# A change to a kernel

A Trainium2 kernel in raw Bass. Each change is traced through the code before it is run; then its result is given, and at the end why.

## The inputs

From the reference program:

~~~python
D_MODEL = 2048
BATCH = 1
SEQ = 256
DEPTH = 2
CHUNK = 64
EPS = 1e-6
M_HEADS = 8
M_DV = D_MODEL // 2 // M_HEADS
M_DK = M_DV // 2
M_CONV = 4
G_HEADS = 4
G_DV = D_MODEL // 2 // G_HEADS
G_DK = G_DV // 2
G_RANK = 16
G_TAU = 16.0
S5_GROUP = 16
S5_GROUPS = D_MODEL // S5_GROUP
S5_STATE = 64
D_FF = ((8 * D_MODEL) // 3 + 127) // 128 * 128
FFN_CONV = 3
M_QK = M_HEADS * M_DK
M_V = M_HEADS * M_DV
G_QK = G_HEADS * G_DK
G_V = G_HEADS * G_DV
SPLITS = (M_QK, M_QK, M_V, M_V, M_HEADS, M_HEADS, G_QK, G_QK, G_V, G_V, G_RANK)
SPLIT_IDX = tuple(np.cumsum(SPLITS)[:-1].tolist())
IN_WIDTH = sum(SPLITS)
MIX_WIDTH = M_V + G_V
N_EVEN = (DEPTH + 1) // 2
N_ODD = DEPTH // 2
kernel_name = "hybrid_mlstm_gla_s5_streaming_encoder"
~~~

The reference program's inputs, by name, type and shape:

~~~text
x: float32 [1, 256, 2048]
norm_mix: float32 [2, 2048]
norm_ffn: float32 [2, 2048]
ffn_w_up: float32 [2, 2048, 11008]
ffn_conv_w: float32 [2, 3, 11008]
ffn_conv_b: float32 [2, 11008]
ffn_w_down: float32 [2, 5504, 2048]
norm_final: float32 [2048]
w_in: float32 [1, 2048, 6176]
m_conv_w: float32 [1, 4, 1024]
m_conv_b: float32 [1, 1024]
m_b_igate: float32 [1, 8]
m_b_fgate: float32 [1, 8]
m_head_norm: float32 [1, 1024]
g_w_gate: float32 [1, 16, 512]
g_b_gate: float32 [1, 512]
g_head_norm: float32 [1, 1024]
w_out: float32 [1, 2048, 2048]
s5_lambda_re: float32 [1, 128, 64]
s5_lambda_im: float32 [1, 128, 64]
s5_log_dt: float32 [1, 128]
s5_b_re: float32 [1, 128, 64, 16]
s5_b_im: float32 [1, 128, 64, 16]
s5_c_re: float32 [1, 128, 16, 64]
s5_c_im: float32 [1, 128, 16, 64]
s5_d: float32 [1, 2048]
s5_w_glu: float32 [1, 2048, 2048]
s5_b_glu: float32 [1, 2048]
~~~

## The kernel

This version passes the check below. Parts that the changes do not touch are left out, as marked.

~~~python
import math
from contextlib import ExitStack, contextmanager
import concourse.bass as bass
from concourse import mybir
P = 128
D = 2048
L = 256
KT = D // P
FF = ((8 * D) // 3 + P - 1) // P * P
FT = FF // P
EPS = 1e-6
M_HEADS, M_DV, M_DK = 8, 128, 64
G_HEADS, G_DV, G_DK, G_RANK, G_TAU = 4, 256, 128, 16, 16.0
HEADS = M_HEADS + G_HEADS
G_ROW = 32
ROWS = G_ROW + HEADS
S5_P, S5_N = 16, 64
S5_G = D // S5_P
PAIRS = S5_G // 2
T5 = 4
# ... lines 21 to 27 stand in the diff
RING = 4
LEAD = 2
LEAD_DN = 3
DOWN_BLOCKS = [8, 7, 7, 7, 7, 7]
ROT_FREE = 19
XA = 8
IN_TILES = 49
B_IN, B_OUT = 0, 2 * IN_TILES
B_UP0 = B_OUT + 2 * KT
B_DN0 = B_UP0 + 4 * FT
B_GLU = B_DN0 + 6 * KT
B_UP1 = B_GLU + 2 * KT
B_DN1 = B_UP1 + 4 * FT
B_END = B_DN1 + 6 * KT
V_GROUPS, V_BLOCKS = 4, 8
Q_OUT = IN_TILES - KT
Q_UP0 = Q_OUT + KT
Q_DN0 = Q_UP0 + 2 * FT
Q_GLU = Q_DN0 + KT
Q_UP1 = Q_GLU + KT
Q_DN1 = Q_UP1 + 2 * FT
N_UP0 = Q_OUT - 1
N_GLU = N_UP0 + 2 * FT
N_UP1 = N_GLU + KT
COLS = {}
_at = 0
for _name, _n in (("g_mix0", KT), ("g_ffn0", KT), ("g_mix1", KT), ("g_ffn1", KT), ("g_final", KT),
                  ("up0", FT * 8), ("up1", FT * 8), ("mconv", 8 * 5), ("b_i", 1), ("b_f", 1),
                  ("b_g", G_HEADS), ("g_mhead", M_HEADS), ("g_ghead", 2 * G_HEADS), ("s5_d", KT),
                  ("b_glu", KT), ("gqk_scale", 2 * G_HEADS),
                  ("inv_dv", 1), ("eps_row", 1), ("one", 1), ("eps", 1)):
    COLS[_name] = _at
    _at += _n
NCOLS = _at
class Chain:
    def __init__(self, eng, sem):
        self.eng, self.sem, self.n, self.off = eng, sem, 0, 0
    def __call__(self, ins):
        self.n += 1
        ins.then_inc(self.sem, 1)
# ... lines 68 to 76 left out
def hybrid_encoder(nc, t, out):
    f32, f32r, i32, u32 = mybir.dt.float32, mybir.dt.float32r, mybir.dt.int32, mybir.dt.uint32
    ACT, ALU = mybir.ActivationFunctionType, mybir.AluOpType
    V, A, G, TE = nc.vector, nc.scalar, nc.gpsimd, nc.tensor
    MUL, ADD, SUB, MAX, MIN = ALU.mult, ALU.add, ALU.subtract, ALU.max, ALU.min
    ctx = ExitStack()
    with ctx:
        def sem(name):
            return ctx.enter_context(nc.semaphore(name))
# ... lines 86 to 112 left out
        ones = sb("ones", [P, P])
        strip = sb("strip", [P, 2 * HEADS - 1])
        ssq = sb("ssq", [P, L])
        root_t, rstd_t = sb("root_t", [P, L // P]), sb("rstd_t", [P, L // P])
        sqt = sb("sqt", [P, L])
        rstd = sb("rstd", [P, L])
# ... lines 119 to 133 left out
        hb_glu = sb("hb_glu", [P, KT])
# ... lines 135 to 161 left out
        with ExitStack() as phase:
            fin_pad = ph("fin_pad", [P, XA, 2, L])
            fin = ph("fin", [P, KT, L])
# ... lines 165 to 167 left out
        pb = psum[2:8]
        def col(name, j=0, n=P):
            return par[0:n, COLS[name] + j:COLS[name] + j + 1]
        ones_l = ones[:, 0:1].broadcast_to([P, L])
# ... lines 172 to 181 left out
        dd, rss, rr = rstd[0:M_HEADS, :], sqt_root[0:ROWS, :], ssq[0:ROWS, :]
# ... lines 183 to 195 left out
        rr5 = rstd[:, 0:C5]
        def tiles(x, k0, k1):
            return x[:, k0:k1, :].rearrange("p k (j c) -> p j k c", j=T5)
# ... lines 199 to 210 left out
        tile_read = sem("tile_read")
        low_done, conv_new = sem("low_done"), sem("conv_new")
        gate_new, glu_new = sem("gate_new"), sem("glu_new")
        consts_ready, masks_ready = sem("consts_ready"), sem("masks_ready")
        act_chain, dve_chain, pool_chain = sem("act_chain"), sem("dve_chain"), sem("pool_chain")
        ssq_ready, norm_sum, norm_root = sem("ssq_ready"), sem("norm_sum"), sem("norm_root")
        last_square = sem("last_square")
        norm_diag, norm_wide = sem("norm_diag"), sem("norm_wide")
        xh_new, xl_new = sem("xh_new"), sem("xl_new")
        poly_new = sem("poly_new")
        gains_in, gl_new, qk_scaled, sum_scaled = sem("gains_in"), sem("gl_new"), sem("qk_scaled"), sem("sum_scaled")
        tanh_done = sem("tanh_done")
        qk_tap = sem("qk_tap")
        scaled_new, tap_new = sem("scaled_new"), sem("tap_new")
        a_new, ah_new, al_new = sem("a_new"), sem("ah_new"), sem("al_new")
        fin_gain = sem("fin_gain")
        fin_new, out_sem = sem("fin_new"), sem("out_sem")
        s5_kt_new, s5_kt_turned = sem("s5_kt_new"), sem("s5_kt_turned")
        s5_p_out, x_free = sem("s5_p_out"), sem("x_free")
        s5_dt_new, s5_cq_new = sem("s5_dt_new"), sem("s5_cq_new")
        s5_b_new, s5_pt_new, s5_bd_new = sem("s5_b_new"), sem("s5_pt_new"), sem("s5_bd_new")
        bc_full = [sem("bc_full0"), sem("bc_full1")]
        s5_dma_p, s5_dma_t = sem("s5_dma_p"), sem("s5_dma_t")
        s5_dma_c = [sem("s5_dma_c0"), sem("s5_dma_c1")]
        rot_new, rot_whole, rot_out = sem("rot_new"), sem("rot_whole"), sem("rot_out")
        z_done, neg2_new, ln_done, lf_new = sem("z_done"), sem("neg2_new"), sem("ln_done"), sem("lf_new")
        rows_new, em_new, a_turned, a_t_new = sem("rows_new"), sem("em_new"), sem("a_turned"), sem("a_t_new")
        v_staged, v_copied = sem("v_staged"), sem("v_copied")
        gla_x, gla_e, gla_qk = sem("gla_x"), sem("gla_e"), sem("gla_qk")
        gla_mm, gla_copied = sem("gla_mm"), sem("gla_copied")
        nm_bc, xe_new, e_new, e_masked = sem("nm_bc"), sem("xe_new"), sem("e_new"), sem("e_masked")
        s_done, st_new, num_done, num_read = sem("s_done"), sem("st_new"), sem("num_done"), sem("num_read")
        rows_done, dd_new, root_rows = sem("rows_done"), sem("dd_new"), sem("root_rows")
        rr_new, rr_bc = sem("rr_new"), sem("rr_bc")
        mix_new, mixh_new, mixl_new = sem("mix_new"), sem("mixh_new"), sem("mixl_new")
        dd_square, gated_new = sem("dd_square"), sem("gated_new")
        us_new, u_out, uk_new = sem("us_new"), sem("u_out"), sem("uk_new")
        u_in = [sem(f"u_in{x}") for x in range(KT // 2)]
        p_full, c_full, t_full, rot_full = ([sem(f"{x}_full{s}") for s in range(SLOTS)] for x in ("p", "c", "t", "rot"))
# ... lines 250 to 255 stand in the diff
        def place(b0, n, j):
            return (b0 + j) % RING, (b0 + j) // RING + 1, n // RING
        def act_split(a, b0, n, i, js):
            for j in js:
                s, first, per = place(b0, n, j)
                a.wait_ge(raw_full[s], 16 * first + 16 * per * i)
                if b0 + j >= RING or not isinstance(i, int):
                    a.wait_ge(block_used, b0 + j - RING + 1 + n * i)
                A.activation(hi[:, s, :], raw[:, s, :], ACT.Copy).then_inc(hi_done, 1)
        def dve_split(v, b0, n, i, js):
            for j in js:
                s, _, _ = place(b0, n, j)
                v.wait_ge(hi_done, b0 + j + 1 + n * i)
                V.tensor_tensor(lo[:, s, :], raw[:, s, :], hi[:, s, :].bitcast(f32),
                                SUB).then_inc(lo_done, 1)
        def pe_tile(p, b0, n, i, j0, q, q_i, blocks, x2, ready, step=None):
            bank = acc[q % 2]
            if q >= 2 or not isinstance(q_i, int):
                p.wait_ge(tile_read, q - 1 + q_i)
            k, total = 0, sum(blocks)
            for m, nk in enumerate(blocks):
                s, _, _ = place(b0, n, j0 + m)
                p.wait_ge(lo_done, b0 + j0 + m + 1 + n * i)
                ready(k + nk)
                for x in range(nk):
                    w = slice(x * P, x * P + P)
                    if step is not None:
                        step(k)
                    if k == 0:
                        TE.matmul(bank[:, :], hi[:, s, w], x2(k)[:, :, :], start=True, stop=False)
                        last = TE.matmul(bank[:, L:], lo[:, s, w], x2(k)[:, 0, :], start=False, stop=False)
                    else:
                        TE.matmul(bank[:, L:], lo[:, s, w], x2(k)[:, 0, :], start=False, stop=False)
                        last = TE.matmul(bank[:, :], hi[:, s, w], x2(k)[:, :, :], start=False,
                                         stop=k == total - 1)
                    k += 1
                last.then_inc(block_used, 1)
        def low_half(a, q, used, **kw):
            a.wait_ge(block_used, used)
            A.activation(lowt[:, q % 2, :], acc[q % 2][:, L:], ACT.Copy, **kw).then_inc(low_done, 1)
# ... lines 296 to 309 left out
        def pe_norm(p, n):
            p.wait_ge(ssq_ready, n - 1)
            p.wait_ge(last_square, n - 1 if n < 3 else n - 2)
            for x in range(L // P):
                TE.matmul(pb[5][:, x:x + 1], ssq[:, x * P:(x + 1) * P], ones[:, 0:1], start=True, stop=False)
                last = TE.matmul(pb[5][:, x:x + 1], sqt_root[:, x * P:(x + 1) * P], ones[:, 0:1], start=False, stop=True)
            last.then_inc(norm_sum, 1)
        def pe_norm_wide(p, n):
            p.wait_ge(norm_diag, n if n < 3 else n - 1)
            TE.matmul(pb[5][:, L:], ones[:, :], rstd[:, :], start=True, stop=True).then_inc(norm_wide, 1)
        def act_norm(a, n):
            a.wait_ge(norm_sum, n)
            A.activation(root_t[:, :], pb[5][:, 0:L // P], ACT.Sqrt, bias=col("eps"),
# ... lines 323 to 329 left out
        def dve_diag(v, chain, n):
            v.wait_ge(norm_root, n)
            chain(V.reciprocal(rstd_t[:, :], root_t[:, :]))
            for x in range(L // P):
                last = V.tensor_scalar(rstd[:, x * P:(x + 1) * P], ident[:, :], rstd_t[:, x:x + 1], None, MUL)
            last.then_inc(norm_diag, 1)
        def dve_spread(v, n):
            v.wait_ge(norm_wide, n if n < 3 else n - 1)
# ... lines 338 to 342 left out
        def gain_high(a, layer, k, done, value):
            a.wait_ge(done, value)
            A.activation(xh_of(layer)[:, bass.ds(k, 1), :], h[:, bass.ds(k, 1), :], ACT.Copy,
# ... lines 346 to 353 left out
        def _(sp):
            sp.dma_start(par[:, 0:KT], t["par"][:, 0:KT]).then_inc(gains_in, 16)
            def load_x(q):
                sp.dma_start(h[:, 4 * q:4 * q + 4, :], t["x"][:, 4 * q:4 * q + 4, :]).then_inc(x_in[q], 16)
            load_x(0)
            sp.dma_start(lam[:, :, :], t["lam"]).then_inc(s5_in, 16)
            def fetch(b0, n, i, j, src, width):
                s, _, _ = place(b0, n, j)
                if b0 + j >= RING or not isinstance(i, int):
                    sp.wait_ge(lo_done, b0 + j - RING + 1 + n * i)
                sp.dma_start(raw[:, s, 0:width], src).then_inc(raw_full[s], 16)
            def fetch_columns(name, b0, blocks, base=0):
# ... lines 366 to 368 left out
                with sp.Fori(1, blocks // 4) as i:
# ... lines 370 to 373 left out
            def fetch_down(name, b0, before=None, start=0):
                w = t[name]
                def pair(i):
                    for m in range(2):
# ... lines 378 to 381 left out
                        for j, nk in enumerate(DOWN_BLOCKS):
# ... lines 383 to 388 left out
                with sp.Fori(start, KT // 2) as i:
                    pair(i)
            def load_bc(i, s):
                kt = 2 * i + s
                if isinstance(i, int):
                    sp.wait_ge(x_free, 1)
                else:
                    sp.wait_ge(s5_kt_new, kt - 1)
                    sp.wait_ge(s5_pt_new, kt - 1)
                for part, name in enumerate(("s5_b", "s5_c")):
                    sp.dma_start(bc_in[:, s, part, :, :, :].rearrange("p m a n -> p (m a n)"),
# ... lines 400 to 407 left out
            sp.dma_start(par[:, KT:], t["par"][:, KT:]).then_inc(params_in, 16)
            sp.dma_start(wg, t["g_w_gate"]).then_inc(gate_in, 16)
# ... lines 410 to 416 left out
            def load_u(x):
                sp.wait_ge(u_out, 16 * (x + 1))
                sp.dma_start(uu[:, x // 2, :, x % 2 * 2:x % 2 * 2 + 2, :].rearrange("p m k c -> p m (k c)"),
                             u_dram[x, :, :].rearrange("(m x) (j n) -> (x j) m n", m=4, j=T5)).then_inc(u_in[x], 16)
            def load_p(kt):
                s = kt % SLOTS
                sp.wait_ge(s5_dma_p, 32 * (kt + 1))
                if kt >= SLOTS:
                    sp.wait_ge(x_done, kt - SLOTS + 1)
                sp.dma_start(p_op[:, s, :, :].rearrange("p x n -> p (x n)"), s5_p[kt, :, :]).then_inc(p_full[s], 16)
            def load_rot(kt):
                s = kt % SLOTS
                if kt >= SLOTS:
                    sp.wait_ge(xo_new, kt - SLOTS + 1)
                sp.dma_start(rot[:, s, :, :, :].rearrange("p a m c -> p a (m c)"),
                             s5_rot[kt, :, :, :]).then_inc(rot_full[s], 16)
            def load_t(kt):
                s = kt % SLOTS
                sp.wait_ge(s5_dma_t, 16 * (kt + 1))
                if kt >= SLOTS:
                    sp.wait_ge(y_done, kt - SLOTS + 1)
                sp.dma_start(t_op[:, s, :, :], s5_t[kt, :, :].rearrange("(m x) (j n) -> (x j) m n", m=4, j=T5)
                             ).then_inc(t_full[s], 16)
            def load_c(kt):
                s = kt % SLOTS
                sp.wait_ge(s5_dma_c[kt % 2], 16 * (kt // 2 + 1))
                if kt >= SLOTS:
                    sp.wait_ge(y_done, kt - SLOTS + 1)
                sp.dma_start(c_op[:, s, :, :].rearrange("p x n -> p (x n)"), s5_c[kt, :, :]).then_inc(c_full[s], 16)
            def freed(groups):
                sp.wait_ge(block_used, B_GLU - len(DOWN_BLOCKS) + groups)
            freed(1)
            load_u(0)
            load_u(1)
            freed(3)
            for kt in range(SLOTS):
                load_p(kt)
                load_rot(kt)
            for kt in range(SLOTS):
                load_t(kt)
                load_c(kt)
                load_u(kt + 2)
            load_u(6)
            load_u(7)
            for kt in range(SLOTS, SLOTS + 3):
                load_p(kt)
            for kt in range(SLOTS, KT):
                if kt + 3 < KT:
                    load_p(kt + 3)
                load_rot(kt)
                load_t(kt)
                load_c(kt)
                if kt in (8, 11):
                    fetch(B_GLU, 4, 0, kt // 3, w[kt // 3, :, :], BW)
            with sp.Fori(1, KT // 2) as i:
                for j in range(4):
                    fetch(B_GLU, 4, i, j, w[4 * i + j, :, :], BW)
            fetch_columns("up1", B_UP1, 4 * FT)
            fetch_down("down1", B_DN1)
# ... lines 476 to 482 stand in the diff
            chain(G.memset(ident[:, :], 0.0))
            chain(G.affine_select(out=ident[:, :], in_=ident[:, :], compare_op=ALU.not_equal, fill=1.0,
                                  base=0, pattern=[[-1, P]], channel_multiplier=1))
            chain(G.memset(strip[:, :], 0.0))
            chain(G.memset(strip[:, HEADS - 1:HEADS], 1.0))
            G.memset(ones[:, :], 1.0).then_inc(consts_ready, 1)
            chain(G.memset(steps[:, :, :, :, :], 0.0))
            for j in range(T5):
                G.memset(steps[:, j, :, :, j], 1.0)
            LN2 = (0.693359375, -2.12194440e-4)
            MAGIC = 1.5 * 2.0 ** 23
            g.wait_ge(s5_in, 16)
            chain(G.tensor_scalar(z(0), lam[:, 2, :], -87.3, 88.0, MAX, MIN))
            chain(G.tensor_scalar(z(1), z(0), 1.0 / math.log(2.0), MAGIC, MUL, ADD))
            chain(G.tensor_scalar(z(1), z(1), MAGIC, None, SUB))
            for part in LN2:
                chain(G.tensor_scalar(z(12), z(1), -part, None, MUL))
                chain(G.tensor_tensor(z(0), z(0), z(12), ADD))
            chain(G.tensor_scalar(z(2), z(0), 1.0 / 8, 1.0, MUL, ADD))
            for k in range(7, 0, -1):
                chain(G.tensor_tensor(z(2), z(2), z(0), MUL))
                ins = G.tensor_scalar(z(2), z(2), 1.0 / k, 1.0, MUL, ADD)
                if k > 1:
                    chain(ins)
                else:
                    ins.then_inc(poly_new, 1)
            chain(G.memset(masks[:, :, :], 0.0))
            n = P // 2
            for m in range(7):
                v = masks[:, m, :].rearrange("p (j w) -> p j w", w=2 * n)
                chain(G.memset(v[:, :, n:], 1.0))
                chain(G.affine_select(out=v, in_=v, compare_op=ALU.is_ge, fill=0.0, base=0,
                                      pattern=[[-2 * n, P // (2 * n)], [0, 2 * n]], channel_multiplier=1))
                ins = G.affine_select(out=v, in_=v, compare_op=ALU.is_ge, fill=0.0, base=n - 1,
                                      pattern=[[2 * n, P // (2 * n)], [0, 2 * n]], channel_multiplier=-1)
                chain(ins) if m < 6 else ins.then_inc(masks_ready, 1)
                n //= 2
            chain(G.memset(rtmp[:, 0, 0:S5_P], 0.0))
            for x in range(P // S5_P):
# ... lines 522 to 557 left out
            def gla_exponents(m):
# ... lines 559 to 563 left out
                mid = b[:, :, 0, n - 1:n].broadcast_to([P, G_HEADS * L // (2 * n), n])
# ... lines 565 to 605 left out
            chain(G.tensor_tensor(skip[:, :, :], rtmp[:, 0, 0:S5_P].unsqueeze(1).broadcast_to([P, KT, S5_P]),
                                  par[:, COLS["s5_d"]:COLS["s5_d"] + KT].unsqueeze(2).broadcast_to([P, KT, S5_P]),
# ... lines 608 to 614 left out
            def turns(n, m0, m1):
# ... lines 616 to 618 left out
                gr, gi = (rho[:, 0, part, pr].unsqueeze(2).broadcast_to([P, m1 - m0, n]) for part in range(2))
# ... lines 620 to 636 left out
            for part, x in enumerate((rot_c, rot_s)):
# ... lines 638 to 670 left out
            def input_powers(kt):
# ... lines 672 to 678 left out
                fr, fi = (coef[:, part, pairs].unsqueeze(2).broadcast_to([P, 4, S5_P]) for part in range(2))
                for x, (b, f) in enumerate(((br, fr), (bi, fi), (br, fi), (bi, fr))):
# ... lines 681 to 685 left out
                for part in range(2):
                    for d in range(2):
                        ins = G.tensor_tensor(
                            pq_pt[:, d], bbar[:, s, :, d, :].unsqueeze(3).broadcast_to([P, 4, S5_P, T5]),
                            pow_in[:, pairs, :, (part + d) % 2].unsqueeze(2).broadcast_to([P, 4, S5_P, T5]), MUL)
                    chain(ins)
                    o = pt[:, s, :, part, :].rearrange("p m (c r) -> p m c r", c=S5_P)
                    ins = G.tensor_tensor(o, pq_pt[:, 0], pq_pt[:, 1], ADD if part else SUB)
                    if part == 0:
                        chain(ins)
                    else:
                        ins.then_inc(s5_pt_new, 1)
                        g.wait_ge(s5_pt_new, kt + 1)
            def tile_squares(kt):
                g.wait_ge(tile_read, Q_DN0 + 1 + kt)
                x = h[:, kt, :]
                chain(G.tensor_tensor(sqt[:, :], x, x, MUL))
                ins = G.tensor_tensor(ssq[:, :], ssq[:, :], sqt[:, :], ADD)
                if kt == KT - 1:
                    ins.then_inc(ssq_ready, 1)
                    g.wait_ge(ssq_ready, 2)
                else:
                    chain(ins)
            for kt in range(KT):
                input_powers(kt)
                if kt >= 1:
                    tile_squares(kt - 1)
            tile_squares(KT - 1)
            g.wait_ge(s5_dma_p, 32 * KT)
            for x in xo:
                chain(G.memset(x.rearrange("p z m c -> p (z m) c")[:, 0:3 * 4, 0], 0.0))
            for kt in range(KT):
                s, o = kt % SLOTS, kt % 2
                g.wait_ge(q_new, kt + 1)
                if kt >= 2:
                    g.wait_ge(y_done, kt - 1)
                for a in range(2):
                    ins = G.tensor_tensor(xo[o][:, 2 * a:2 * a + 2, :, 1:], qq[:, o, :, :, 0:C5 - 1],
                                          rot[:, s, a, :, 0:C5 - 1].unsqueeze(1).broadcast_to([P, 2, 4, C5 - 1]), MUL)
                chain(ins)
# ... lines 726 to 731 stand in the diff
            def x_high(q):
                for k in range(4 * q, 4 * q + 4):
                    gain_high(a, -1, k, x_in[q], 16)
            def x_square(q):
                A.activation(x_sq[:, q, :, :], h[:, 4 * q:4 * q + 4, :], ACT.Square).then_inc(sq_new, 1)
            a.wait_ge(consts_ready, 1)
            A.activation(sqt_root[:, 0:1], ones[:, 0:1], ACT.Copy)
            a.wait_ge(gains_in, 16)
            x_high(0)
            act_split(a, B_IN, 4, 0, range(1))
            x_high(1)
            x_high(2)
            act_split(a, B_IN, 4, 0, range(1, 2))
            x_high(3)
            act_split(a, B_IN, 4, 0, range(2, 3))
            x_square(0)
            act_split(a, B_IN, 4, 0, range(3, 4))
            x_square(1)
            act_split(a, B_IN + 4, 4, 0, range(1))
            x_square(2)
            act_split(a, B_IN + 4, 4, 0, range(1, 2))
            x_square(3)
            a.wait_ge(params_in, 16)
            def gqk_low(n):
                low_half(a, 1 + n, B_IN + 4 + 2 * n, scale=col("gqk_scale", n))
            gqk_low(0)
            act_split(a, B_IN + 4, 4, 0, range(2, 4))
            gqk_low(1)
            act_split(a, B_IN + 8, 4, 0, range(2))
            act_norm(a, 1)
            gqk_low(2)
            act_split(a, B_IN + 8, 4, 0, range(2, 4))
            gqk_low(3)
            act_split(a, B_IN + 12, 4, 0, range(2))
            gqk_low(4)
            act_split(a, B_IN + 12, 4, 0, range(2, 4))
            a.wait_ge(z_done, 1)
            for x in range(G_HEADS):
                ins = A.activation(xk[:, 1, x, :], pb[x // 2][:, (x % 2) * L:(x % 2) * L + L], ACT.Identity,
# ... lines 771 to 809 left out
            for i in range(8):
# ... lines 811 to 814 left out
                if i % 2 == 1:
                    g = i // 2
                    a.wait_ge(block_used, B_IN + 34 + V_BLOCKS * (g + 1))
                    A.activation(vals[:, 1, 4 * P * g:4 * P * (g + 1)], (pb[5] if g % 2 == 0 else acc[1])[:, :],
                                 ACT.Copy, scale=rstd_t[:, 1:2]).then_inc(v_copied, 1)
            def numerators(m):
                a.wait_ge(num_done, m + 1)
                if m < M_HEADS:
                    if m >= 1:
                        a.wait_ge(rows_done, m)
                    A.activation(nt[:, m, :], pb[4][:, 0:L], ACT.Copy)
                    A.activation(sq[:, 0:L], pb[4][:, 0:L], ACT.Square).then_inc(num_read, 1)
                else:
# ... lines 828 to 830 left out
                    A.activation(nt[:, x:x + 2, :], bank[:, :].rearrange("p (a b) -> p a b", a=2), ACT.Copy)
                    A.activation(tab[:, m % 2, :], bank[:, :], ACT.Square).then_inc(num_read, 1)
            for k in range(16):
# ... lines 834 to 844 left out
                if k == 15:
                    a.wait_ge(dd_new, 1)
                    A.activation(rss, rss, ACT.Sqrt, bias=col("eps_row", n=ROWS),
# ... lines 848 to 858 left out
            def mix_high(q):
                a.wait_ge(mix_new, 2 * q + 2)
                A.activation(ah[:, 4 * q:4 * q + 4, :], nt[:, 4 * q:4 * q + 4, :], ACT.Copy).then_inc(mixh_new, 1)
# ... lines 862 to 876 left out
            def ffn(b_up, b_dn, q_up, n, layer):
# ... lines 878 to 889 left out
                def high(i, to, at):
                    a.wait_ge(a_new, layer * FT + i + 1)
                    A.activation(to[:, bass.ds(i - at, 1), 0, :], th[:, 1:2, :], ACT.Copy).then_inc(ah_new, 1)
# ... lines 893 to 909 left out
                if layer == 0:
                    up_pair(1, aa, 0)
                    a.wait_ge(rot_new, 1)
                    A.activation(rot_c[:, :, 1:MID], rot_c[:, :, C5 - 1:MID:-1], ACT.Copy)
                    up_pair(2, aa, 0)
                    A.activation(rot_s[:, :, 1:MID], rot_s[:, :, C5 - 1:MID:-1], ACT.Copy,
                                 scale=-1.0).then_inc(rot_whole, 1)
                    a.wait_ge(rot_whole, 1)
                    with a.Fori(3, KT + 3) as i:
                        up_pair(i, aa, 0)
                        for part, x in enumerate((rot_c, rot_s)):
# ... lines 921 to 923 left out
                    a.wait_ge(rot_out, 32 * KT)
                    with a.Fori(ROT_FREE, FT - 1) as i:
                        up_pair(i, aa, 0)
                else:
                    with a.Fori(1, XA) as i:
                        up_pair(i, aa, 0)
                    with a.Fori(XA, XA + KT) as i:
                        up_pair(i, xx, XA)
                    with a.Fori(XA + KT, FT - 1) as i:
                        up_pair(i, aa, 0)
                up_pair(FT - 1, aa, 0, last=True)
                if layer == 0:
                    down_and_store(0, 0)
                    down_and_store(0, 1)
                    with a.Fori(1, KT // 2 - 1) as i:
                        down_and_store(i, 0)
                        down_and_store(i, 1)
                    down_and_store(KT // 2 - 1, 0)
                    down_and_store(KT // 2 - 1, 1)
                    gained(KT // 2 - 1, 1)
                    store_u(KT // 2 - 1)
                    a.wait_ge(norm_sum, 3)
                    A.activation(sqt_root[:, 0:C5], pb[5][:, 0:C5], ACT.Sqrt, bias=col("eps"),
                                 scale=1.0 / D).then_inc(norm_root, 1)
                    store_c(KT // 2 - 1, 1)
                    store_p_t(KT // 2 - 1, 1)
                else:
                    def final_gain(k):
                        a.wait_ge(tile_read, Q_DN1 + 1 + k)
                        A.activation(fin[:, bass.ds(k, 1), :], h[:, bass.ds(k, 1), :], ACT.Copy,
                                     scale=par[:, bass.ds(COLS["g_final"] + k, 1)]).then_inc(fin_gain, 1)
                    def down(i, m, end):
                        act_split(a, b_dn + LEAD_DN, 12, i, range(6 * m, 6 * m + 2))
                        if m == 1 or not (isinstance(i, int) and i == 0):
                            final_gain(2 * i + m - 1)
                        act_split(a, b_dn + LEAD_DN, 12, i, range(6 * m + 2, end))
                    down(0, 0, 6)
                    down(0, 1, 12)
                    with a.Fori(1, KT // 2 - 1) as i:
                        down(i, 0, 6)
# ... lines 964 to 969 stand in the diff
                a.wait_ge(s5_kt_new, kt + 1)
                a.dma_start(s5_c[kt, :, :], cp[:, s, :, :, :].rearrange("p a m n -> p (a m n)")
                            ).then_inc(s5_dma_c[s], 16)
            def gained(i, s):
                kt = 2 * i + s
                a.wait_ge(tile_read, Q_DN0 + 1 + kt)
                A.activation(us[:, :, bass.ds(kt, 1), :].squeeze(2),
                             h[:, bass.ds(kt, 1), :].squeeze(1).rearrange("p (c j) -> p j c", j=T5), ACT.Copy,
                             scale=par[:, bass.ds(COLS["g_mix1"] + kt, 1)]).then_inc(us_new, 1)
            def store_u(i):
                a.wait_ge(us_new, 2 * i + 2)
                if not (isinstance(i, int) and i == 0):
                    a.wait_ge(u_out, 16 * i)
                a.dma_start(u_dram[i, :, :].rearrange("p (j n) -> p j n", j=T5),
                            us[:, :, bass.ds(2 * i, 2), :].rearrange("p j k c -> p j (k c)")).then_inc(u_out, 16)
            def diagonal(i, s):
                kt = 2 * i + s
                a.wait_ge(s5_b_new, kt + 1)
                if not (isinstance(i, int) and i == 0):
                    a.wait_ge(s5_kt_turned, kt - 1)
                for two in range(2):
                    r = slice(S5_N * two, S5_N * (two + 1))
                    ins = A.activation(bd[r, s, :, :, S5_P * two:S5_P * (two + 1)], bbar[r, s, :, :, :], ACT.Copy)
                ins.then_inc(s5_bd_new, 1)
            def store_p_t(i, s):
                kt = 2 * i + s
                a.wait_ge(s5_kt_turned, kt + 1)
                if not (isinstance(i, int) and kt == 0):
                    a.wait_ge(s5_dma_p, 32 * kt)
                    a.wait_ge(s5_dma_t, 16 * kt)
                A.activation(pt_t.rearrange("p (w m n) -> p m w n", w=2, m=4),
                             pb[0][:, :].rearrange("p (m w n) -> p m w n", m=4, w=2), ACT.Copy)
                k = pb[2][:, 0:S5_P * T5].rearrange("p (c r) -> p c r", r=T5)
                for j in range(T5):
                    ins = A.activation(k_win[:, j, :, j:T5], k[:, :, 0:T5 - j], ACT.Copy)
                ins.then_inc(s5_p_out, 1)
                a.wait_ge(s5_p_out, kt + 1)
                half = 4 * S5_N
                for part in range(2):
                    a.dma_start(s5_p[kt, :, half * part:half * (part + 1)].rearrange("(w x) n -> x w n", w=2),
# ... lines 1010 to 1029 left out
            def steps_of(kt):
                if kt >= 2:
                    a.wait_ge(q_new, kt - 1)
                A.activation(rdat[:, kt % 2, :, 1:], r_step[:, 4 * kt:4 * kt + 4].unsqueeze(2).broadcast_to(
                    [P, 4, C5 - 1]), ACT.Copy).then_inc(r_new, 1)
# ... lines 1035 to 1039 left out
            def move_y(x):
                k0, k1 = Y_PARTS[x]
                a.wait_ge(yg_pair, k1 // 2)
                for m in range(4):
                    a.dma_start(ych[2 * S5_P * m:2 * S5_P * (m + 1), k0 // 4, :, k0 % 4:k0 % 4 + k1 - k0, :]
                                .rearrange("p j k c -> p j (k c)"),
                                yg[:, k0 // 4, m, k0 % 4:k0 % 4 + k1 - k0, :].rearrange("p k c -> p (k c)")
                                ).then_inc(ys_in[x], 16)
            def gelu_high(x):
                k0, k1 = Y_PARTS[x]
                a.wait_ge(ys_in[x], 64)
                A.activation(tiles(xh, k0, k1), ych[:, k0 // 4, :, k0 % 4:k0 % 4 + k1 - k0, :], ACT.Copy).then_inc(glh_new, 1)
            def gate(i, m):
                low_half(a, Q_GLU + m, B_GLU + 2 * m + 2 + 8 * i)
                a.wait_ge(tile_read, Q_GLU + 1 + m + 4 * i)
                A.activation(th[:, m % 2, :], sumt[:, (Q_GLU + m) % 2, :], ACT.Tanh, scale=0.5,
                             bias=hb_glu[:, bass.ds(4 * i + m, 1)]).then_inc(tanh_done, 1)
            a.wait_ge(x_zero, 1)
            steps_of(0)
            steps_of(1)
            for kt in range(KT + 2):
                if kt + 2 < KT:
                    steps_of(kt + 2)
                if kt >= 3 and kt % 2 == 1:
                    gelu((kt - 3) // 2)
                    if kt in (5, 9, 13, 15, 17):
                        move_y((5, 9, 13, 15, 17).index(kt))
                if kt == 10:
                    a.wait_ge(s5_dma_t, 16 * KT)
                    a.wait_ge(u_out, 8 * KT)
                    for x in range(2):
                        a.wait_ge(s5_dma_c[x], 8 * KT)
                if kt in (10, 14):
                    gelu_high((kt - 10) // 4)
                if kt == 15:
                    gelu_high(2)
                    act_split(a, B_GLU + LEAD, 8, 0, range(0, 2))
            gelu_high(3)
            gelu_high(4)
            gate(0, 0)
            def glu_tile(i, m):
                act_split(a, B_GLU + LEAD, 8, i, range(2 * m, 2 * m + 1))
                gain_high(a, 1, 4 * i + m - 1, glu_new, 4 * i + m)
                act_split(a, B_GLU + LEAD, 8, i, range(2 * m + 1, 2 * m + 2))
                gate(i, m)
            for m in range(1, 4):
                glu_tile(0, m)
            with a.Fori(1, KT // 4) as i:
                for m in range(4):
# ... lines 1089 to 1094 stand in the diff
            def x_low(k0, k1):
                for k in range(k0, k1):
                    gain_low(v, -1, k)
            x_low(0, 4)
            dve_split(v, B_IN, 4, 0, range(1))
            x_low(4, 12)
            dve_split(v, B_IN, 4, 0, range(1, 2))
            x_low(12, KT)
            dve_split(v, B_IN, 4, 0, range(2, 4))
            v.wait_ge(block_used, 2)
            V.tensor_scalar(rows[:, 0, :], acc[0][0:8, 0:L], 1.0, None, MUL)
            V.tensor_scalar(rows[:, 1, :], acc[0][32:40, 0:L], 1.0, None, MUL)
            V.tensor_scalar(glr, acc[0][64:80, 0:L], 1.0, None, MUL).then_inc(tile_read, 1)
            dve_split(v, B_IN + 4, 4, 0, range(1))
            v.wait_ge(poly_new, 1)
            chain(V.tensor_scalar(z(3).bitcast(i32), z(1), 127.0, None, ADD))
            chain(V.tensor_scalar(z(4).bitcast(i32), z(3).bitcast(i32), 23, None, ALU.logical_shift_left))
            chain(V.tensor_tensor(z(5), z(2), z(4), MUL))
            chain(V.tensor_tensor(z(16), lam[:, 0, :], lam[:, 0, :], MUL))
            chain(V.tensor_tensor(z(21), lam[:, 1, :], lam[:, 1, :], MUL))
            chain(V.tensor_tensor(z(16), z(16), z(21), ADD))
            V.reciprocal(z(17), z(16)).then_inc(s5_dt_new, 1)
            v.wait_ge(sq_new, 2)
            chain(V.tensor_tensor(x_sq[:, 0], x_sq[:, 0], x_sq[:, 1], ADD))
            dve_split(v, B_IN + 4, 4, 0, range(1, 2))
            def gqk_raw(n):
                v.wait_ge(low_done, 1 + n)
                V.scalar_tensor_tensor(gqk[:, n, :], acc[(1 + n) % 2][:, 0:L], col("gqk_scale", n),
                                       lowt[:, (1 + n) % 2, :], MUL, ADD).then_inc(tile_read, 1)
            def gqk_scaled(n0, n1):
                v.wait_ge(tile_read, 1 + n1)
                x = gqk[:, n0:n1, :]
                V.tensor_tensor(x, x, rw.unsqueeze(1).broadcast_to([P, n1 - n0, L]), MUL)
            v.wait_ge(params_in, 16)
            gqk_raw(0)
            v.wait_ge(sq_new, 3)
            chain(V.tensor_tensor(x_sq[:, 0], x_sq[:, 0], x_sq[:, 2], ADD))
            dve_split(v, B_IN + 4, 4, 0, range(2, 3))
            v.wait_ge(sq_new, 4)
# ... lines 1134 to 1228 left out
            def gla_copy(m):
# ... lines 1230 to 1239 left out
                for x in range(2):
                    ins = V.copy_predicated(at[:, 2 * x:2 * x + 2, 0::2, :],
                                            mask.unsqueeze(1).unsqueeze(1).broadcast_to([P, 2, 2, P]),
# ... lines 1243 to 1277 left out
            def mixed(x):
# ... lines 1279 to 1282 left out
                else:
                    r = pb[5 if x < 6 else 2][:, x % 2 * L:x % 2 * L + L].unsqueeze(1).broadcast_to([P, 2, L])
# ... lines 1285 to 1435 left out
            def output_products(i, s, part):
                kt = 2 * i + s
                cr, ci = bc_in[:, s, 1, :, 0, :], bc_in[:, s, 1, :, 1, :]
                for d, (x, y) in enumerate(((cr, 2 * part), (ci, 1 - part))):
                    last = V.tensor_tensor(
                        pq_cp[:, d], x.unsqueeze(3).broadcast_to([P, 4, S5_P, T5]),
                        powers[:, bass.ds(4 * kt, 4), 0:T5, y].unsqueeze(2).broadcast_to([P, 4, S5_P, T5]), MUL)
# ... lines 1443 to 1469 left out
            V.tensor_scalar(hb_glu[:, :], par[:, COLS["b_glu"]:COLS["b_glu"] + KT], 0.5, None, MUL)
# ... lines 1471 to 1473 left out
            def scaled(q, k0, k1):
                for x in range(2 * q + k0 // 2, 2 * q + k1 // 2):
                    v.wait_ge(u_in[x], 16)
                x = uu[:, q, :, k0:k1, :]
                V.tensor_tensor(x, x, rr5.unsqueeze(1).unsqueeze(1).broadcast_to([P, 4, k1 - k0, C5]),
                                MUL).then_inc(uk_new, 1)
            def rotate_in(kt):
# ... lines 1481 to 1486 left out
                for a, to in enumerate((by_cos[o], by_sin[o])):
                    ins = V.tensor_tensor(to, x, rot[:, s, a, :, :].unsqueeze(1).broadcast_to([P, 2, 4, C5]), MUL)
# ... lines 1489 to 1505 left out
            def gelu_low(x):
                k0, k1 = Y_PARTS[x]
                v.wait_ge(glh_new, x + 1)
                V.tensor_tensor(tiles(xl, k0, k1), ych[:, k0 // 4, :, k0 % 4:k0 % 4 + k1 - k0, :],
                                tiles(xh, k0, k1).bitcast(f32), SUB).then_inc(gll_new, 1)
# ... lines 1511 to 1551 left out
            for k0, k1 in OUT_PARTS:
                v.wait_ge(fin_gain, k1)
                x = fin[:, k0:k1, :]
                V.tensor_tensor(x, x, pb[5][:, L:].unsqueeze(1).broadcast_to([P, k1 - k0, L]), MUL).then_inc(fin_new, 1)
        @block.tensor
        def _(p):
# ... lines 1558 to 1583 left out
            def first_norm(k):
                if k == 10:
                    p.wait_ge(first_sum, 1)
                    for x in range(L // P):
                        last = TE.matmul(pb[5][:, x:x + 1], ssq[:, x * P:(x + 1) * P], ones[:, 0:1],
# ... lines 1589 to 1648 left out
            def scores(m):
# ... lines 1650 to 1656 left out
                TE.matmul(pb[s][:, 0:L], ident[0:HEADS, m:m + 1].broadcast_to([HEADS, P]), neg_m,
# ... lines 1658 to 1722 left out
            for x in range(4):
                bank = pb[(0, 1, 3, 4)[x]]
                for e in range(2):
                    m = 2 * x + e
                    last = TE.matmul(bank[:, e * L:(e + 1) * L], ident[0:M_HEADS, m:m + 1].broadcast_to([M_HEADS, P]),
                                     rr[0:M_HEADS, :], start=True, stop=True)
                last.then_inc(rr_bc, 1)
            for m in range(G_HEADS):
                last = TE.matmul(pb[5 if m < 2 else 2][:, m % 2 * L:m % 2 * L + L],
                                 ident[G_ROW:ROWS, G_ROW + m:G_ROW + m + 1].broadcast_to([HEADS, P]),
# ... lines 1733 to 1836 left out
                            last = TE.matmul(bank[r, cols[m]], c_op[r, s, 4 * part + m, :], xo[o][r, x, m, :],
                                             start=False, stop=x == 2, skip_group_check=True)
                last.then_inc(y_done, 1)
            chunk_states(0)
            chunk_states(1)
            p.wait_ge(s5_p_out, KT)
            chunk_states(2)
            for kt in range(3, KT + 1):
                if kt < KT:
                    chunk_states(kt)
                chunk_outputs(kt - 3)
            def glu_part(m, k0, k1):
                bank = acc[(Q_GLU + m) % 2]
                for k in range(k0, k1):
                    s, _, _ = place(B_GLU, 4, 2 * m + k // BT)
                    w = slice(k % BT * P, k % BT * P + P)
                    if k % BT == 0:
                        p.wait_ge(lo_done, B_GLU + 2 * m + k // BT + 1)
                    for x, (k_first, _) in enumerate(Y_PARTS):
                        if k == k_first:
                            p.wait_ge(gll_new, x + 1)
                    if k == 0:
                        TE.matmul(bank[:, :], hi[:, s, w], xx[:, k, :, :], start=True, stop=False)
                        last = TE.matmul(bank[:, L:], lo[:, s, w], xx[:, k, 0, :], start=False, stop=False)
                    else:
                        TE.matmul(bank[:, L:], lo[:, s, w], xx[:, k, 0, :], start=False, stop=False)
                        last = TE.matmul(bank[:, :], hi[:, s, w], xx[:, k, :, :], start=False, stop=k == KT - 1)
                return last
            p.wait_ge(q_new, KT - 1)
            glu_part(0, 0, 8).then_inc(block_used, 1)
            chunk_outputs(KT - 2)
            glu_part(0, 8, 12)
            p.wait_ge(q_new, KT)
            glu_part(1, 0, 6)
            chunk_outputs(KT - 1)
            glu_part(1, 6, 12)
            glu_part(0, 12, KT).then_inc(block_used, 1)
            glu_part(1, 12, KT).then_inc(block_used, 2)
            pairs_of_tiles(B_GLU, Q_GLU, KT // 2, xx_at, always, start=1)
            ffn(B_UP1, B_DN1, Q_UP1, Q_DN1, 4, 1)
            pe_norm(p, 5)
            pe_norm_wide(p, 5)
def _blocks(w, columns):
    import numpy as np
    k, n = w.shape
    w = w.reshape(k // (BT * P), BT, P, columns, P).transpose(3, 0, 2, 1, 4)
    return np.ascontiguousarray(w).reshape(columns * (k // (BT * P)), P, BW)
def _channels(x):
    import numpy as np
    return np.moveaxis(x.reshape(*x.shape[:-1], -1, P), -1, 0)
def lay_out(inp):
    import numpy as np
    f = {k: np.asarray(v) for k, v in inp.items()}
    z = np.float32
    arrays = {}
    arrays["x"] = _channels(f["x"][0].T.reshape(KT, P, L).transpose(0, 2, 1).reshape(KT * L, P)).reshape(P, KT, L)
    w = f["w_in"][0]
    at = np.cumsum([0, 512, 512, 1024, 1024, 8, 8, 512, 512, 1024, 1024, 16])
    mq, mk, mv, mo, mi, mf, gq, gk, gv, gg, glr = (w[:, at[n]:at[n + 1]] for n in range(11))
    gate = np.zeros((D, P), z)
    gate[:, 0:8], gate[:, 32:40], gate[:, 64:80] = mi, mf, glr
    wide = np.concatenate([mv, gv], 1).reshape(V_BLOCKS, 2, P, V_GROUPS, 4 * P).transpose(3, 0, 2, 1, 4)
    arrays["w_in"] = np.concatenate([_blocks(np.concatenate([gate, gq, gk, mq, mk], 1), 17),
                                     np.ascontiguousarray(wide).reshape(V_GROUPS * V_BLOCKS, P, BW),
                                     _blocks(np.concatenate([mo, gg], 1), KT)])
    arrays["w_out"] = _blocks(f["w_out"][0], KT)
    arrays["glu"] = _blocks(f["s5_w_glu"][0], KT)
    for n in range(2):
        up = f["ffn_w_up"][n].reshape(D, 2, FT, P).transpose(0, 2, 1, 3).reshape(D, 2 * FT * P)
        arrays[f"up{n}"] = _blocks(up, 2 * FT)
        down = f["ffn_w_down"][n].reshape(FT, P, KT, P).transpose(2, 1, 0, 3)
        arrays[f"down{n}"] = np.ascontiguousarray(down).reshape(KT, P, FT * P)
    par = np.zeros((P, NCOLS), z)
    def put(name, x):
        x = x.reshape(x.shape[0], -1)
        par[0:x.shape[0], COLS[name]:COLS[name] + x.shape[1]] = x
    for name, x in (("g_mix0", f["norm_mix"][0]), ("g_mix1", f["norm_mix"][1]), ("g_ffn0", f["norm_ffn"][0]),
                    ("g_ffn1", f["norm_ffn"][1]), ("g_final", f["norm_final"]), ("b_g", f["g_b_gate"][0]),
                    ("g_mhead", f["m_head_norm"][0]), ("g_ghead", f["g_head_norm"][0]), ("s5_d", f["s5_d"][0]),
                    ("b_glu", f["s5_b_glu"][0])):
        put(name, _channels(x))
    for n in range(2):
        taps = np.concatenate([f["ffn_conv_w"][n], f["ffn_conv_b"][n][None]])
        put(f"up{n}", taps.reshape(4, 2, FT, P).transpose(3, 2, 1, 0))
# ... lines 1921 to 1956 left out
~~~

## The check

Each version is built for the chip and then run in the instruction-level simulator with its race detector on. The run must end, and the outputs must be finite and agree with the reference within bounds. A version can fail by a data race, a semaphore race, a deadlock, NaN or inf, wrong values, a read of memory that it has not written, or a refusal by the build. The simulator fills memory that was never written with NaN and refuses most reads of bytes that still belong to an earlier tile. The race detector takes semaphore waits and drains, with what follows from them, as order. Queue order serves between TensorE's matmuls and transposes, except in the row-tile case below; on another engine it does not order a compute instruction's write after an earlier compute instruction's read, whatever the distance. It also counts as data races, when nothing orders them, two engines on one PSUM bank and 32-partition quadrant, reads included; two matmuls from different row tiles of one tiling mode into one bank and quadrant; and two Pool instructions in which different Q7 cores both read or both write the same 16 partitions, the cores being counted from each operand's start partition. A wait on an engine's compute instruction covers its earlier compute instructions. Most reads of SBUF or PSUM bytes last written under another tensor's name are refused, padding included.

## Change 1, to the kernel above

~~~diff
--- before.py
+++ after.py
@@ -21,7 +21,8 @@
 C5 = L // T5
 MID = C5 // 2
 SLOTS = 4
-OUT_PARTS = [(0, 4), (4, 8), (8, 12), (12, 14), (14, 16)]
+OUT_PARTS = [(0, 4), (4, 8), (8, 10), (10, 12)]
+OUT_POOL = [(12, 14), (14, 16)]
 Y_PARTS = [(0, 4), (4, 8), (8, 12), (12, 14), (14, 16)]
 BT = 8
 BW = BT * P
@@ -250,6 +251,7 @@
         x_zero = sem("x_zero")
         x_done, x_read, in_new = sem("x_done"), sem("x_read"), sem("in_new")
         r_new, q_new, xo_new = sem("r_new"), sem("q_new"), sem("xo_new")
+        rstd_kept, fin_pool = sem("rstd_kept"), sem("fin_pool")
         y_done, yg_pair = sem("y_done"), sem("yg_pair")
         ys_in = [sem(f"ys_in{x}") for x in range(len(Y_PARTS))]
         glh_new, gll_new = sem("glh_new"), sem("gll_new")
@@ -476,7 +478,7 @@
             for q, (k0, k1) in enumerate(OUT_PARTS):
                 sp.wait_ge(fin_new, q + 1)
                 sp.dma_start(out[:, k0:k1, :], fin[:, k0:k1, :]).then_inc(out_sem, 16)
-            sp.wait_ge(out_sem, 16 * len(OUT_PARTS))
+            sp.wait_ge(out_sem, 16 * (len(OUT_PARTS) + len(OUT_POOL)))
         @block.gpsimd
         def _(g):
             chain = Chain(g, pool_chain)
@@ -726,6 +728,11 @@
                 G.tensor_tensor(xo[o][:, 0, :, 1:], xo[o][:, 0, :, 1:], xo[o][:, 3, :, 1:], SUB).then_inc(xo_new, 1)
             pool_squares(g, chain, 4, 0, glu_new)
             pool_squares(g, chain, 5, Q_DN1)
+            g.wait_ge(rstd_kept, 1)
+            for k0, k1 in OUT_POOL:
+                g.wait_ge(fin_gain, k1)
+                x = fin[:, k0:k1, :]
+                G.tensor_tensor(x, x, rstd[:, :].unsqueeze(1).broadcast_to([P, k1 - k0, L]), MUL).then_inc(fin_pool, 1)
         @block.scalar
         def _(a):
             chain = Chain(a, act_chain)
@@ -964,6 +971,7 @@
                         down(i, 1, 12)
                     down(KT // 2 - 1, 0, 6)
                     down(KT // 2 - 1, 1, 12 - LEAD_DN)
+                    A.activation(root_t[0:1, 0:1], ones[0:1, 0:1], ACT.Sqrt)
                     final_gain(KT - 1)
             def store_c(i, s):
                 kt = 2 * i + s
@@ -1089,6 +1097,11 @@
                     glu_tile(i, m)
             ffn(B_UP1, B_DN1, Q_UP1, 4, 1)
             act_norm(a, 5)
+            a.wait_ge(norm_wide, 4)
+            A.activation(rstd[:, :], pb[5][:, L:], ACT.Copy).then_inc(rstd_kept, 1)
+            for q, (k0, k1) in enumerate(OUT_POOL):
+                a.wait_ge(fin_pool, q + 1)
+                a.dma_start(out[:, k0:k1, :], fin[:, k0:k1, :]).then_inc(out_sem, 16)
         @block.vector
         def _(v):
             chain = Chain(v, dve_chain)
~~~

### Trace

1. Hunks in order.
 - Constants: `OUT_PARTS` becomes (0,4), (4,8), (8,10), (10,12); a new `OUT_POOL` holds (12,14), (14,16).
 - Two semaphores, `rstd_kept` and `fin_pool`.
 - Sync queue: the last wait on `out_sem` becomes 16 * (4 + 2) = 96.
 - Pool tail: waits `rstd_kept` at 1, then per part waits `fin_gain` at 14 and 16, multiplies `fin[:, k0:k1, :]` in place by `rstd`, and increments `fin_pool`.
 - Scalar, inside layer 1 of `ffn`: a Sqrt of `ones[0:1, 0:1]` into `root_t[0:1, 0:1]`.
 - Scalar tail: waits `norm_wide` at 4, copies `pb[5][:, L:]` into `rstd`, increments `rstd_kept`, then issues two output DMAs behind `fin_pool` 1 and 2.
 - The Vector queue has no changed line, but its loop `for k0, k1 in OUT_PARTS` now makes four trips.

2. Coverage and counts. Vector covers tiles 0 to 11 in four trips, and each adds 1 to `fin_new`. Sync waits `fin_new` at 1, 2, 3, 4 and issues four DMAs. Scalar issues two, for tiles 12-13 and 14-15. All sixteen tiles go out once, in disjoint slices. `out_sem` receives 6 * 16 = 96, and the only printed wait on it is for 96. That needs every increment, so it cannot be met by a subset. This accounting closes.

3. Can the new waits hang? Scalar order is: last `final_gain(KT - 1)`, `act_norm(a, 5)`, wait `norm_wide` 4, copy, wait `fin_pool`. `norm_wide` 4 comes from `pe_norm_wide(p, 5)`, since `n if n < 3 else n - 1` gives 4 for n = 5. That matmul waits `norm_diag` 4, which Vector's `dve_diag` raises after `norm_root`, which `act_norm` feeds. Nothing in that path needs the new copy. Pool's `pool_squares(g, chain, 5, Q_DN1)` precedes its wait for `rstd_kept`, so the sums that feed the norm are already issued. Pool then needs `fin_gain` 16, raised earlier on Scalar. No cycle appears.

4. New write of `root_t[0:1, 0:1]`. Does it disturb a live value? `act_norm(a, 5)` later rewrites all of `root_t[:, :]`, the Sqrt over `pb[5][:, 0:L // P]`. The last earlier reader is the `V.reciprocal` of norm 4, and that is followed by `norm_diag`, the wide matmul and the whole of the second up phase, on which Scalar's down phase depends through `block_used` and `tile_read`. The operand `ones` was filled before `consts_ready`, which Scalar waited on. One partition and one element from SBUF to SBUF is a plain activation. It probably brings the Sqrt table in early; the numbers do not depend on it.

5. New write of `rstd`. Earlier users for norm 5 are Vector, `V.tensor_scalar(rstd[:, x * P:(x + 1) * P], ident[:, :], ...)`, and TensorE, `TE.matmul(pb[5][:, L:], ones[:, :], rstd[:, :], ...)`. The matmul waits for `norm_diag`, and `norm_wide` is attached to the matmul itself. Scalar waits for `norm_wide` 4 before overwriting. Vector's write and TensorE's read are therefore both finished. Pool reads `rstd` only after `rstd_kept` 1, raised by the copy. The bytes are written under the name `rstd`, so Pool's read is of initialised data.

6. Pool operands. `fin` and `rstd` are SBUF, so the ban on Pool touching PSUM is respected. Shapes are [P, 2, L] on all three operands, with a stride-zero middle dimension on `rstd` only. All start at partition 0, so each Q7 core keeps to its own 16 partitions. `fin_gain` 14 means tiles 0 to 13 are scaled, and 16 means all of them. In-place writes are disjoint from Vector's tiles 0 to 11. The output DMAs wait `fin_pool` 1 and 2, so they read finished tiles. This closes too.

7. PSUM. The new Scalar line reads bank `pb[5]`, columns L onward, on all 128 partitions:
`A.activation(rstd[:, :], pb[5][:, L:], ACT.Copy).then_inc(rstd_kept, 1)`.
Who else is on that bank then? The Vector loop is
`v.wait_ge(fin_gain, k1)` followed by `V.tensor_tensor(x, x, pb[5][:, L:].unsqueeze(1).broadcast_to([P, k1 - k0, L]), MUL)`.
It reads the same columns of the same bank, in all four quadrants, four times. Is there an order between the two engines?

8. Vector before Scalar would need Scalar to wait on something Vector raises at or after its last part. Scalar's wait is `norm_wide` 4, raised by TensorE before Vector may read the result. Its later waits are on `fin_pool`, which comes after the copy. So Scalar never waits for `fin_new`.

9. Scalar before Vector would need Vector to wait on `rstd_kept` or on something behind it. The printed waits are `fin_gain` at 4, 8, 10 and 12. Those are raised by `final_gain` during the down phase, before `act_norm(a, 5)`. `rstd_kept` is a new name whose only printed wait is Pool's, and the diff adds nothing to Vector. The lines just before the loop (1511 to 1551) are left out, but they are unchanged and cannot name a semaphore made by this change. An older semaphore raised by Scalar after the copy does not serve either: from the copy on come only `rstd_kept` and `out_sem`, and the only printed wait on `out_sem` is the sync queue's.

10. Timing makes it real as well. Both engines become free at `norm_wide` 4: Vector must be behind that matmul to use its result, and its first three `fin_gain` thresholds are long met. Scalar's copy of 256 columns and Vector's first multiply of 4 * 256 elements start almost together on one bank. The Trainium skill's PSUM page counts ScalarE-read with VectorE-read on one bank and quadrant as a collision, with wrong data for the readers, and the check counts reads too.

11. Weighing. Counts, coverage, waits, SBUF order and operand legality hold on the printed lines. The one fault is the unordered pair of reads of `pb[5]` by Scalar and Vector, present on every schedule because no semaphore path joins them. Nothing earlier in the run is altered in a way that would fail first. The forecast is a data race, in its PSUM bank conflict form, at the tail of the kernel.

Verdict before the run: it fails with a data race (chance of passing: 4 in 100).

### Result

The version failed with a data race.

~~~text
RaceCondition: Single-core race (core 0)
WRITE(root_t) without proper synchronization with prior op WRITE(root_t) which is Activation instruction #1725, but this WRITE is only synchronized with Activation instructions through #1724.
Prior Instruction I-4316 : ACT Activation out=[dt.float32@root_t_set:[[2, 1], [1, 1]]] in=[dt.float32@ones_set:[[128, 1], [1, 1]], 0, 1, 0] func=ActivationFunctionType.Sqrt 
Current Instruction I-4320 : ACT Activation wait:S[norm_sum]>=5 out=[dt.float32@root_t_set:[[2, 128], [1, 2]]] in=[dt.float32@bank7_set:[[512, 128], [1, 2]], dt.float32@par_set+873:[[874, 128], [1, 1]], 0.00048828125, 0] func=ActivationFunctionType.Sqrt  update:S[norm_root]++1
~~~

## Trying a fix

The message names two Scalar writes of `root_t`: prior I-4316, the new Sqrt of one element (Activation #1725), and current I-4320, the Sqrt of `act_norm(a, 5)` with `norm_sum` >= 5, covered only through #1724. Step 4 called the later rewrite harmless, but queue order alone does not order two Scalar writes. The added Sqrt raises no semaphore and set this off. The instruction behind it, `final_gain(KT - 1)`, raises `fin_gain` to 16, and a wait on it covers the Sqrt. A repair must put that wait before `act_norm(a, 5)`; this keeps the early Sqrt and needs no new semaphore. The same lack of order stands at the tail: steps 7 to 9 found Scalar's copy and Vector's multiplies reading `pb[5][:, L:]` unordered. Vector has to wait for `rstd_kept` 1 before its first part.

~~~diff
--- before.py
+++ after.py
@@ -1097,4 +1097,5 @@
                     glu_tile(i, m)
             ffn(B_UP1, B_DN1, Q_UP1, 4, 1)
+            a.wait_ge(fin_gain, KT)
             act_norm(a, 5)
             a.wait_ge(norm_wide, 4)
@@ -1563,4 +1564,5 @@
             dve_last_square(v, tile_read, Q_DN1 + KT)
             dve_norm(v, chain, 5)
+            v.wait_ge(rstd_kept, 1)
             for k0, k1 in OUT_PARTS:
                 v.wait_ge(fin_gain, k1)
~~~

`fin_gain` gets one increment per tile, so 16 is reached by the instruction right behind the early Sqrt and already in Scalar's own queue. Vector's wait ends at Scalar's copy, which needs `norm_wide` 4 but nothing from Vector's output loop, so no cycle appears and the bank readers become ordered. Counts stay: `out_sem` 96, `fin_new` 4. The remaining risk is a fault in the Pool tail or in left-out Vector lines before the loop, which the first stop hid; it looks small. Chance of passing: 88 in 100.

The patched version passed the check.

The pass confirms that the two waits together satisfy the check and end without a deadlock; the patched version was not run on a chip. The patch cures the first fault. The wait of Vector was not tested alone. "A repair must put that wait before `act_norm(a, 5)`" is too strong: another destination for the early Sqrt, one that nothing else uses, would also serve. "Vector has to wait for `rstd_kept` 1 before its first part" is too strong as well: the two reads of the bank need an order, in either direction, or separate banks.

## Why change 1 failed

The deciding rule comes from the check and the message: waits and drains, with what follows from them, are order, while queue order between two compute instructions of one engine other than TensorE is not. Before the change the dummy Sqrt did not exist, and on the printed lines the write of `root_t` in one norm was separated from the next by the waits on `norm_root`, `norm_diag` and `norm_sum`. Scalar also had no read of `pb[5][:, L:]` beside the output loop.

For a chip the pair of writes is unclear. The Trainium skill's pages call ScalarE's queue strict FIFO and report stale same-engine reads after a write. Late landing would leave a wrong root in one element (not run).

The trace in hindsight. The outcome was forecast, but by a wrong cause. Step 4 found the guilty line and closed it on earlier readers; "`act_norm(a, 5)` later rewrites all of `root_t[:, :]`" is itself the second write. Step 11 is false in "The one fault is the unordered pair of reads of `pb[5]`", in its claim that SBUF order holds, and in "Nothing earlier in the run is altered in a way that would fail first": `act_norm(a, 5)` precedes the copy.

Steps 7 to 10 describe a second race, likely real by the printed waits, though the run stopped before it and no run showed it. Step 9 set aside left-out lines by a sound argument. The patched version lacks it: Vector waits for `rstd_kept` before its first part. The Trainium skill's PSUM page says that such a bank collision also happens on a chip: it raises an error, and the colliding readers mostly get wrong data.

To carry over. When a dummy activation is added to warm a table, check that every other access to the bytes it writes is ordered against it by a wait or a drain, a later write on the same engine outside TensorE included; a later full rewrite without such order is a conflict under this check, not a protection.
